# A change to a kernel

A Trainium2 kernel in Tile. Each change is traced through the code before it is run; then its result is given, and at the end why.

## The inputs

From the reference program:

~~~python
D_MODEL = 1024
BATCH = 1
SEQ = 256
DEPTH = 1
BLOCK = 128
EPS = 1e-6
MLA_HEADS = 8
MLA_NOPE = 64
MLA_ROPE = 32
MLA_V = 64
MLA_KV_RANK = 256
ROPE_THETA = 10000.0
DIL_PATTERNS = ((128, 1), (512, 4), (2048, 16))
N_DIL_GROUPS = 3
DIL_HEADS = 8
DIL_HEAD_DIM = 64
N_EXPERT_GROUPS = 4
EXPERTS_PER_GROUP = 8
N_EXPERTS = N_EXPERT_GROUPS * EXPERTS_PER_GROUP
TOP_K_EXPERT = 2
D_FF_EXPERT = 256
MLA_Q_COLS = MLA_HEADS * (MLA_NOPE + MLA_ROPE)
DIL_COLS = 3 * N_DIL_GROUPS * DIL_HEADS * DIL_HEAD_DIM
GATE_COLS = 2 * D_MODEL
IN_COLS = MLA_Q_COLS + MLA_KV_RANK + MLA_ROPE + DIL_COLS + GATE_COLS
DEPTH_2 = 2
HEAD_DIM = 128
MOBA_HEADS = 4
RET_HEADS = 4
MOBA_BLOCK = 256
MOBA_TOPK = 3
MOBA_QCHUNK = 32
RET_CHUNK = 128
CONV_WIDTH = 3
PEER_HEADS = 8
PEER_NKEYS = 128
PEER_NEXPERTS = PEER_NKEYS * PEER_NKEYS
PEER_TOPK = 16
PEER_DKEY = 256
PEER_TOKCHUNK = 128
N_EVEN = (DEPTH_2 + 1) // 2
N_ODD = DEPTH_2 // 2
MOBA_W = MOBA_HEADS * HEAD_DIM
RET_W = RET_HEADS * HEAD_DIM
def setup_inputs(seed=0):
    out = dict(first_inputs(seed))
    for name, value in second_inputs(seed + 1).items():
        if name != "x":
            out[name + "_2"] = value
    return out
def setup_inputs(seed=0):
    import zlib
    import numpy as np
    out = dict(_drawn_inputs(seed))
    spreads = {}
    factors = {'b_gate': 8.0,
     'q_norm_mla': 5.386,
     'k_norm_mla': 4.509,
     'q_norm_dil': 8.0,
     'b_router_group': 24.736,
     'b_router_expert': 3.621,
     'norm_ffn_2': 5.43,
     'final_norm_2': 8.004}
    for name, (base, spread) in spreads.items():
        noise = np.random.default_rng([zlib.crc32(name.encode()), seed]).standard_normal(out[name].shape)
        drawn = base * np.exp(spread * noise) if base else spread * noise
        out[name] = jnp.asarray(drawn.astype(out[name].dtype))
    for name, factor in factors.items():
        out[name] = (out[name] * factor).astype(out[name].dtype)
    return out
~~~

## The kernel

This version passes the check below. Parts that the changes do not touch are left out, as marked.

~~~python
import math
from contextlib import ExitStack
import numpy as np
import concourse.bass as bass
import concourse.tile as tile
from concourse import mybir
from concourse._compat import with_exitstack
F32 = mybir.dt.float32
F32R = mybir.dt.float32r
F16 = mybir.dt.float16
I32 = mybir.dt.int32
U32 = mybir.dt.uint32
AF = mybir.ActivationFunctionType
OP = mybir.AluOpType
AX = mybir.AxisListType
PSUM = bass.MemoryType.PSUM
T = 256
D = 1024
KD = 8
EPS = 1e-6
NEG = -1e30
GSC = 2.0 ** 14
ROWS = ["norm_attn", "norm_ffn", "mix0", "ffn0", "mix1", "ffn1", "final"]
C_OFF = {}
C_N = 0
def _c(name, n):
    global C_N
    C_OFF[name] = (C_N, n)
    C_N += n
# ... lines 30 to 33 left out
G_OFF = {}
G_N = 0
# ... lines 36 to 41 left out
    def put(name, a):
        o, n = C_OFF[name]
        c[:, o:o + n] = a.reshape(128, n)
# ... lines 45 to 85 left out
def lay_out(i):
    f = {k: np.asarray(v) for k, v in i.items()}
    o = {}
    def tchunks(w):
        M = w.shape[1] // 128
        return w.reshape(KD, 128, M, 128).transpose(2, 1, 0, 3).reshape(M, 128, 1024)
    def nchunks(w):
        C = w.shape[1] // 512
        return w.reshape(4, 2, 128, C, 512).transpose(3, 0, 2, 1, 4).reshape(C * 4, 128, 1024)
    def padcols(w, groups):
        out = np.zeros((w.shape[0], 128 * len(groups)), np.float32)
        for j, (dst, a, b) in enumerate(groups):
            out[:, j * 128 + dst:j * 128 + dst + b - a] = w[:, a:b]
        return out
# ... lines 100 to 121 left out
    def put(name, a):
        of, n = G_OFF[name]
        g[:, of:of + n] = a.reshape(n, 128).T
# ... lines 125 to 158 left out
class Stream:
    def __init__(self, k, ap, base=0):
        self.k, self.ap, self.base = k, ap, base
    def __call__(self, j):
        k = self.k
        raw = k.ring.tile([128, 1024], F32, name="raw", bufs=k.n_raw)
        k.nc.sync.dma_start(raw, self.ap[self.base + j])
        return k.split(raw, "w", k.n_split)
class K:
    def __init__(self, tc, ctx, io, out, stop=None):
        self.tc, self.nc, self.io, self.out, self.stop = tc, tc.nc, io, out, stop
        self.n_raw, self.n_split = 4, 3
        self.ring = ctx.enter_context(tc.tile_pool(name="ring", bufs=1))
        self.keep = ctx.enter_context(tc.tile_pool(name="keep", bufs=1))
        self.ps = ctx.enter_context(tc.tile_pool(name="ps", bufs=1, space=PSUM))
    def split(self, x, tag, bufs=1, pool=None, shape=None):
        pool = pool or self.ring
        shape = shape or list(x.shape)
        hi = pool.tile(shape, F32R, name=tag + "h", bufs=bufs)
        lo = pool.tile(shape, F32R, name=tag + "l", bufs=bufs)
        self.nc.scalar.activation(hi, x, AF.Copy)
        self.nc.vector.tensor_tensor(lo, x, hi.bitcast(F32), op=OP.subtract)
        return hi, lo
    def mm(self):
        return self.ps.tile([128, 512], F32, name="mm", bufs=4)
    def big(self):
        return self.ps.tile([128, 1024], F32, name="big", bufs=2)
    def cst(self, name):
        t, base = self.c[name]
        o, n = C_OFF[name]
        return t[:, o - base:o - base + n]
    def load_consts(self, pool, first, last):
        a, b = C_OFF[first][0], sum(C_OFF[last])
        t = pool.tile([128, b - a], F32, name="c_" + first)
        self.nc.scalar.dma_start(t, self.io["const"][:, a:b])
        for n, (o, w) in C_OFF.items():
            if a <= o < b:
                self.c[n] = (t, a)
    def gain(self, name, j=0, n=1):
        o, _ = G_OFF[name]
        return self.g[:, o + j:o + j + n]
    def setup(self):
        nc, keep = self.nc, self.keep
        self.x = keep.tile([128, KD, T], F32, name="x")
        self.c = {}
        self.g = keep.tile([128, G_N], F32, name="g")
        nc.scalar.dma_start(self.x, self.io["xT"])
        nc.scalar.dma_start(self.g, self.io["gains"])
        self.load_consts(keep, "ident", "iota")
        self.ones = keep.tile([128, 128], F32, name="ones")
        nc.vector.memset(self.ones, 1.0)
        self.eps = keep.tile([128, 1], F32, name="eps")
        nc.vector.memset(self.eps, EPS)
        self.id = self.cst("ident")
        self.xh = keep.tile([128, KD, T], F32R, name="xh")
        self.xl = keep.tile([128, KD, T], F32R, name="xl")
    def rsqrt(self, out, ss, n, tmp):
        self.nc.scalar.activation(tmp, ss, AF.Sqrt, bias=self.eps, scale=1.0 / n)
        self.nc.vector.reciprocal(out, tmp)
    def norm_x(self, name, pool):
        nc = self.nc
        ss = self.mm()
        for k in range(KD):
            sq = pool.tile([128, T], F32, name="sq", bufs=2)
            nc.scalar.activation(sq, self.x[:, k], AF.Square)
            nc.tensor.matmul(ss[:, :T], self.ones, sq, start=k == 0, stop=k == KD - 1)
        sd = pool.tile([128, T], F32, name="nsd")
        r = pool.tile([128, T], F32, name="nr")
        self.rsqrt(r, ss[:, :T], D, sd)
        for k in range(KD):
            xn = pool.tile([128, T], F32, name="xn", bufs=2)
            nc.vector.scalar_tensor_tensor(xn, self.x[:, k], self.gain(name, k), r, op0=OP.mult, op1=OP.mult)
            nc.scalar.activation(self.xh[:, k], xn, AF.Copy)
            nc.vector.tensor_tensor(self.xl[:, k], xn, self.xh[:, k].bitcast(F32), op=OP.subtract)
    def three(self, out, w, x, first, last):
        mm = self.nc.tensor.matmul
        mm(out, w[0], x[0], start=first, stop=False)
        mm(out, w[0], x[1], start=False, stop=False)
        mm(out, w[1], x[0], start=False, stop=last)
    def xpart(self, k):
        return self.xh[:, k], self.xl[:, k]
    def projT(self, out, w, xp=None, nk=KD, w0=0):
        xp = xp or self.xpart
        for k in range(nk):
            s = slice((w0 + k) * 128, (w0 + k + 1) * 128)
            self.three(out, (w[0][:, s], w[1][:, s]), xp(k), k == 0, k == nk - 1)
    def projN(self, stream, j, xp=None):
        xp = xp or self.xpart
        out = [self.mm() for _ in range(2)]
        for c in range(4):
            w = stream(j + c)
            for kk in range(2):
                k = 2 * c + kk
                s = slice(kk * 512, (kk + 1) * 512)
                xh, xl = xp(k)
                for t in range(2):
                    ts = slice(t * 128, (t + 1) * 128)
                    mm = self.nc.tensor.matmul
                    mm(out[t], xh[:, ts], w[0][:, s], start=k == 0, stop=False)
                    mm(out[t], xh[:, ts], w[1][:, s], start=False, stop=False)
                    mm(out[t], xl[:, ts], w[0][:, s], start=False, stop=k == 7)
        return out
    def residual(self, m, psum):
        self.nc.vector.tensor_tensor(self.x[:, m], psum, self.x[:, m], op=OP.add)
    def softmax(self, s, H, n, pool):
        nc = self.nc
        mx = pool.tile([128, H], F32, name="mx", bufs=2)
        nc.vector.tensor_reduce(mx, s, axis=AX.X, op=OP.max)
        nc.vector.tensor_scalar(mx, mx, -1.0, None, op0=OP.mult)
        sm = pool.tile([128, H], F32, name="sm", bufs=2)
        for h in range(H):
            nc.scalar.activation(s[:, h], s[:, h], AF.Exp, bias=mx[:, h:h + 1], accum_out=sm[:, h:h + 1])
        rs = pool.tile([128, H], F32, name="rs", bufs=2)
        nc.vector.reciprocal(rs, sm)
        for h in range(H):
            nc.vector.tensor_scalar(s[:, h], s[:, h], rs[:, h:h + 1], None, op0=OP.mult)
    def causal(self, qT, kT, dq, v, oT, H, dv, pool, scale=None):
        nc = self.nc
        tri = self.cst("tri")
        per = 128 // dv
        for h0 in range(0, H, 2):
            P = []
            for tt in range(2):
                n = 128 * (tt + 1)
                S = self.mm()
# ... lines 284 to 286 left out
                p = pool.tile([128, 2, n], F32, name=f"p{tt}", bufs=2)
                nc.vector.tensor_tensor(p, S[:, :2 * n].rearrange("p (h n) -> p h n", h=2),
                                        tri[:, None, 256 - n:].to_broadcast([128, 2, n]), op=OP.add)
                self.softmax(p, 2, n, pool)
                P.append(p)
            for j in range(2):
                h = h0 + j
                pt = self.mm()
                nc.tensor.transpose(pt[:, 0:128], P[0][:, j], self.id)
                nc.tensor.transpose(pt[:, 128:256], P[1][:, j, 0:128], self.id)
                nc.tensor.transpose(pt[:, 256:384], P[1][:, j, 128:256], self.id)
                pts = pool.tile([128, 384], F32, name="pts", bufs=2)
                nc.scalar.activation(pts, pt[:, :384], AF.Copy)
                if h % per == 0:
                    o = self.mm()
                r = slice((h % per) * dv, (h % per + 1) * dv)
                nc.tensor.matmul(o[r, :T], v(0, h), pts[:, :256], start=True, stop=False)
                nc.tensor.matmul(o[r, 128:T], v(1, h), pts[:, 256:384], start=False, stop=True)
                if h % per == per - 1:
                    nc.scalar.activation(oT(h // per), o[:, :T], AF.Copy)
    def dil_attention(self, qT, kT, v, oT, pool):
        nc = self.nc
        for h in range(8):
            r = slice((h % 2) * 64, (h % 2 + 1) * 64)
            P = []
            slope = 2.0 ** -(h + 1.0)
            for tt in range(2):
                n = 128 * (tt + 1)
                S = self.big()
# ... lines 316 to 318 left out
                p = pool.tile([128, 3 * n], F32, name=f"pd{tt}", bufs=2)
                nc.vector.scalar_tensor_tensor(p, self.cst(f"dist{tt}"), -slope, S[:, :3 * n],
                                               op0=OP.mult, op1=OP.add)
                self.softmax(p[:, None, :], 1, 3 * n, pool)
# ... lines 323 to 325 left out
            for g in range(3):
                pt = self.mm()
                nc.tensor.transpose(pt[:, 0:128], P[0][:, g * 128:(g + 1) * 128], self.id)
                nc.tensor.transpose(pt[:, 128:256], P[1][:, g * 256:g * 256 + 128], self.id)
                nc.tensor.transpose(pt[:, 256:384], P[1][:, g * 256 + 128:g * 256 + 256], self.id)
                pts = pool.tile([128, 384], F32, name="pts", bufs=2)
                nc.scalar.activation(pts, pt[:, :384], AF.Copy)
                c = g * 512 + h * 64
                nc.tensor.matmul(o[r, :T], v[:, 0, c:c + 64], pts[:, :256], start=g == 0, stop=False)
                nc.tensor.matmul(o[r, 128:T], v[:, 1, c:c + 64], pts[:, 256:384], start=False, stop=g == 2)
            if h % 2 == 1:
                nc.scalar.activation(oT[:, h // 2], o[:, :T], AF.Copy)
    def angles(self, pool):
        nc = self.nc
        pi = pool.tile([128, T], I32, name="posi")
# ... lines 341 to 343 left out
        pf = pool.tile([128, T], F32, name="posf")
        nc.vector.tensor_copy(pf, pi)
        ang = pool.tile([128, T], F32, name="ang")
        nc.vector.tensor_scalar(ang, pf, self.cst("freq"), None, op0=OP.mult)
        out = []
        magic = 1.5 * 2.0 ** 23
        for nm, shift in (("mcos", 0.25), ("msin", 0.0)):
            n = pool.tile([128, T], F32, name="turn")
# ... lines 352 to 354 left out
            y = pool.tile([128, T], F32, name="red")
# ... lines 356 to 363 left out
            t = pool.tile([128, T], F32, name=nm)
            nc.scalar.activation(t, y, AF.Sin)
            out.append(t)
        return out
    def block1(self):
        nc, tc = self.nc, self.tc
        st = Stream(self, self.io["wA"])
        with tc.tile_pool(name="b1n", bufs=1) as pool:
            self.norm_x("norm_attn", pool)
        with tc.tile_pool(name="b1", bufs=1) as pool:
            self.load_consts(pool, "ones64", "tri")
            mcos, msin = self.angles(pool)
            sc = pool.tile([128, 4], F32, name="sc")
# ... lines 377 to 381 left out
            sq = pool.tile([128, 2 * T], F32, name="sq2", bufs=2)
# ... lines 383 to 386 left out
            sd = pool.tile([128, 512], F32, name="sd", bufs=2)
            rr = pool.tile([128, 512], F32, name="rr", bufs=2)
            self.rsqrt(rr[:, :T], ss[:, :T], 256, sd[:, :T])
            cn = pool.tile([128, 2, T], F32, name="cn")
            for m in range(2):
                nc.vector.scalar_tensor_tensor(cn[:, m], pc[:, m * T:(m + 1) * T], self.gain("norm_ckv", m),
                                               rr[:, :T], op0=OP.mult, op1=OP.mult)
            ch, cl = self.split(cn, "cn", pool=pool)
            def cpart(k):
                return ch[:, k], cl[:, k]
            pk = self.mm()
            self.projT(pk[:, :T], st(2))
            krow = pool.tile([128, T], F32, name="krow")
            nc.scalar.activation(krow, pk[:, :T], AF.Copy, scale=self.gain("kg"))
            ksq = pool.tile([128, T], F32, name="ksq")
            nc.scalar.activation(ksq, pk[:, :T], AF.Square)
            def rotate(x, n):
                rot = self.mm()
                nc.tensor.matmul(rot[:, :n], self.cst("perm96"), x, start=True, stop=True)
                a = slice(64, 96)
                H = n // T
                xr = x[a].rearrange("p (h t) -> p h t", t=T)
                tmp = pool.tile([128, 512], F32, name="rtmp", bufs=2)
                tr = tmp[a, :n].rearrange("p (h t) -> p h t", t=T)
                nc.vector.tensor_tensor(tr, rot[a, :n].rearrange("p (h t) -> p h t", t=T),
                                        msin[a, None, :].to_broadcast([32, H, T]), op=OP.mult)
                nc.vector.tensor_tensor(xr, xr, mcos[a, None, :].to_broadcast([32, H, T]), op=OP.mult)
                nc.vector.tensor_tensor(xr, xr, tr, op=OP.add)
            rotate(krow, T)
            qT = pool.tile([128, 8, T], F32, name="qT", tag="qT")
            for h in range(0, 8, 2):
# ... lines 418 to 420 left out
                q2 = qT[:, h:h + 2].rearrange("p h t -> p (h t)")
                nc.scalar.activation(q2, pq, AF.Copy, scale=sc[:, 0:1])
                sq = pool.tile([128, 512], F32, name="sq2", bufs=2)
                nc.scalar.activation(sq, pq, AF.Square)
                ss = self.mm()
                nc.tensor.matmul(ss, self.ones, sq, start=True, stop=True)
                sd = pool.tile([128, 512], F32, name="sd", bufs=2)
                rr = pool.tile([128, 512], F32, name="rr", bufs=2)
# ... lines 429 to 431 left out
            kT = pool.tile([128, 8, T], F32, name="kT", tag="kT")
            for h in range(0, 8, 2):
# ... lines 434 to 438 left out
                k2 = kT[:, h:h + 2].rearrange("p h t -> p (h t)")
                nc.scalar.activation(k2, pq, AF.Copy, scale=self.gain("kg"))
                sq = pool.tile([128, 512], F32, name="sq2", bufs=2)
                nc.scalar.activation(sq, pq, AF.Square)
# ... lines 443 to 447 left out
                sd = pool.tile([128, 512], F32, name="sd", bufs=2)
                rr = pool.tile([128, 512], F32, name="rr", bufs=2)
                self.rsqrt(rr, ss, 96, sd)
                nc.vector.tensor_tensor(k2, k2, rr, op=OP.mult)
            vm = pool.tile([128, 2, 512], F32, name="vm")
            w = st(13)
            for t in range(2):
                pv = self.mm()
                ts = slice(t * 128, (t + 1) * 128)
                for k in range(2):
                    s = slice(k * 512, (k + 1) * 512)
                    nc.tensor.matmul(pv, ch[:, k, ts], w[0][:, s], start=k == 0, stop=False)
                    nc.tensor.matmul(pv, ch[:, k, ts], w[1][:, s], start=False, stop=False)
                    nc.tensor.matmul(pv, cl[:, k, ts], w[0][:, s], start=False, stop=k == 1)
                nc.scalar.activation(vm[:, t], pv, AF.Copy)
            o = pool.tile([128, 8, T], F32, name="o")
            self.causal(lambda h: qT[:96, h], lambda h: kT[:96, h], 96,
                        lambda s, h: vm[:, s, h * 64:(h + 1) * 64], lambda j: o[:, j], 8, 64, pool)
            vd = pool.tile([128, 2, 1536], F32, name="vd")
            for c in range(3):
                pv = self.projN(st, 14 + 4 * c)
                for t in range(2):
                    nc.scalar.activation(vd[:, t, c * 512:(c + 1) * 512], pv[t], AF.Copy)
            qd = pool.tile([128, 12, T], F32, name="qd")
            kd = pool.tile([128, 12, T], F32, name="kd")
            for i in range(0, 24, 2):
# ... lines 474 to 478 left out
                sq = pool.tile([128, 512], F32, name="sq2", bufs=2)
                nc.scalar.activation(sq, pq, AF.Square)
                ss = self.mm()
                nc.tensor.matmul(ss, self.cst("ones64"), sq, start=True, stop=True)
                sd = pool.tile([128, 512], F32, name="sd", bufs=2)
                rr = pool.tile([128, 512], F32, name="rr", bufs=2)
# ... lines 485 to 487 left out
            gt = pool.tile([128, 16, T], F32, name="gt")
            for m in range(16):
                pg = self.mm()
                self.projT(pg[:, :T], st(50 + m))
                nc.scalar.activation(gt[:, m], pg[:, :T], AF.Sigmoid, bias=self.gain("b_gate", m))
            self.dil_attention(qd, kd, vd, o[:, 4:], pool)
            if self.stop == "o":
                nc.sync.dma_start(self.out.rearrange("(k p) t -> p k t", p=128), o)
                return True
            oh = pool.tile([128, 8, T], F32R, name="oh", tag="qT")
            ol = pool.tile([128, 8, T], F32R, name="ol", tag="kT")
            for k in range(8):
                nc.scalar.activation(oh[:, k], o[:, k], AF.Copy)
                nc.vector.tensor_tensor(ol[:, k], o[:, k], oh[:, k].bitcast(F32), op=OP.subtract)
            for m in range(8):
                w = st(66 + m)
                pa = self.mm()
                self.projT(pa[:, :T], w, lambda k: (oh[:, k], ol[:, k]), 4, 0)
                self.projT(pa[:, T:], w, lambda k: (oh[:, 4 + k], ol[:, 4 + k]), 4, 4)
                a = pool.tile([128, T], F32, name="ma", bufs=2)
                b = pool.tile([128, T], F32, name="mb", bufs=2)
                nc.vector.tensor_tensor(a, pa[:, :T], gt[:, m], op=OP.mult)
                nc.vector.tensor_tensor(b, pa[:, T:], gt[:, 8 + m], op=OP.mult)
                nc.vector.tensor_tensor(a, a, b, op=OP.add)
                nc.scalar.activation(self.xh[:, m], a, AF.Copy)
                nc.vector.tensor_tensor(self.xl[:, m], a, self.xh[:, m].bitcast(F32), op=OP.subtract)
            for m in range(8):
                po = self.mm()
                self.projT(po[:, :T], st(74 + m))
                self.residual(m, po[:, :T])
    def moe(self):
        nc, tc = self.nc, self.tc
        st = Stream(self, self.io["wM"])
        with tc.tile_pool(name="moe", bufs=1) as pool:
            self.norm_x("norm_ffn", pool)
            wr = pool.tile([128, KD, 36], F32, name="wr")
            nc.scalar.dma_start(wr, self.io["wr"])
            br = pool.tile([128, 36], F32, name="br")
            b = self.io["br"]
            nc.gpsimd.dma_start(br, bass.AP(tensor=b.tensor, offset=b.offset, ap=[[0, 128], [1, 36]]))
            wrh, wrl = self.split(wr, "wr", pool=pool)
            CT = pool.tile([32, T], F32, name="CT")
            for t in range(2):
                ts = slice(t * 128, (t + 1) * 128)
                pl = self.mm()
                for k in range(KD):
                    nc.tensor.matmul(pl[:, :36], self.xh[:, k, ts], wrh[:, k], start=k == 0, stop=False)
                    nc.tensor.matmul(pl[:, :36], self.xh[:, k, ts], wrl[:, k], start=False, stop=False)
                    nc.tensor.matmul(pl[:, :36], self.xl[:, k, ts], wrh[:, k], start=False, stop=k == 7)
                lg = pool.tile([128, 40], F32, name="lg", bufs=2)
                nc.vector.memset(lg[:, 4:8], NEG)
                nc.vector.tensor_tensor(lg[:, 0:4], pl[:, 0:4], br[:, 0:4], op=OP.add)
                nc.vector.tensor_tensor(lg[:, 8:40], pl[:, 4:36], br[:, 4:36], op=OP.add)
                m8 = pool.tile([128, 8], F32, name="m8", bufs=2)
                i8 = pool.tile([128, 8], U32, name="i8", bufs=2)
                nc.vector.max(m8, lg[:, 0:8])
                nc.vector.max_index(i8, m8, lg[:, 0:8])
                w = pool.tile([128, 16], F32, name="rw", bufs=2)
                nc.vector.tensor_scalar(w[:, 0:1], m8[:, 0:1], -1.0, None, op0=OP.mult)
                ex = pool.tile([128, 8], F32, name="ex", bufs=2)
                nc.scalar.activation(ex, lg[:, 0:8], AF.Exp, bias=w[:, 0:1], accum_out=w[:, 1:2])
                nc.vector.tensor_copy(w[:, 2:3], i8[:, 0:1])
                pen = pool.tile([128, 4], F32, name="pen", bufs=2)
                nc.vector.tensor_scalar(pen, self.cst("iota")[:, 0:4], w[:, 2:3], NEG, op0=OP.not_equal, op1=OP.mult)
                el = pool.tile([128, 4, 8], F32, name="el", bufs=2)
                nc.vector.tensor_tensor(el, lg[:, 8:40].rearrange("p (g e) -> p g e", g=4),
                                        pen[:, :, None].to_broadcast([128, 4, 8]), op=OP.add)
                e2 = el.rearrange("p g e -> p (g e)")
                m82 = pool.tile([128, 8], F32, name="m82", bufs=2)
                i82 = pool.tile([128, 8], U32, name="i82", bufs=2)
# ... lines 558 to 564 left out
                nc.vector.tensor_copy(w[:, 11:13], i82[:, 0:2])
                io = self.cst("iota")[:, 0:32]
                c0 = pool.tile([128, 32], F32, name="c0", bufs=2)
                c1 = pool.tile([128, 32], F32, name="c1", bufs=2)
                nc.vector.tensor_scalar(c0, io, w[:, 11:12], w[:, 9:10], op0=OP.is_equal, op1=OP.mult)
                nc.vector.tensor_scalar(c1, io, w[:, 12:13], w[:, 10:11], op0=OP.is_equal, op1=OP.mult)
                nc.vector.tensor_tensor(c0, c0, c1, op=OP.add)
                pt = self.mm()
                nc.tensor.transpose(pt[:32, :128], c0, self.id)
                nc.vector.tensor_copy(CT[:, ts], pt[:32, :128])
            acc = [self.big(), self.big()]
            for e in range(32):
                pc = self.mm()
                nc.tensor.matmul(pc[:, :T], self.id[:32, e:e + 1].to_broadcast([32, 128]), CT, start=True, stop=True)
                cb = pool.tile([128, T], F32, name="cb", bufs=2)
                nc.scalar.activation(cb, pc[:, :T], AF.Copy)
                pg, pu = self.mm(), self.mm()
                for m in range(2):
                    self.projT(pg[:, m * T:(m + 1) * T], st(6 * e + m))
                for m in range(2):
                    self.projT(pu[:, m * T:(m + 1) * T], st(6 * e + 2 + m))
                he = pool.tile([128, 2, T], F32, name="he", bufs=2)
                nc.scalar.activation(he.rearrange("p m t -> p (m t)"), pg, AF.Silu)
                nc.vector.tensor_tensor(he, he, cb[:, None, :].to_broadcast([128, 2, T]), op=OP.mult)
                hf = he.rearrange("p m t -> p (m t)")
                nc.vector.tensor_tensor(hf, hf, pu, op=OP.mult)
                hh = self.split(he, "he", bufs=2, pool=pool)
                for k in range(2):
                    w = st(6 * e + 4 + k)
                    for m in range(8):
                        o = acc[m // 4][:, (m % 4) * T:(m % 4 + 1) * T]
                        s = slice(m * 128, (m + 1) * 128)
                        self.acc3(o, (w[0][:, s], w[1][:, s]), (hh[0][:, k], hh[1][:, k]),
                                  e == 0 and k == 0, e == 31 and k == 1, m)
            for m in range(8):
                self.residual(m, acc[m // 4][:, (m % 4) * T:(m % 4 + 1) * T])
    def acc3(self, out, w, x, first, last, m):
        mm = self.nc.tensor.matmul
        mm(out, w[0], x[0], start=first and m % 2 == 0, stop=False, skip_group_check=True)
        mm(out, w[0], x[1], start=False, stop=False, skip_group_check=True)
        mm(out, w[1], x[0], start=False, stop=last, skip_group_check=True)
    def even(self):
        nc, tc = self.nc, self.tc
        st = Stream(self, self.io["wB"])
        with tc.tile_pool(name="even", bufs=1) as pool:
            self.norm_x("mix0", pool)
            self.load_consts(pool, "tri", "decay")
            cos, sin = self.cst("r2cos"), self.cst("r2sin")
            def rope_heads(name, j0, scale):
                dst = pool.tile([128, 4, T], F32, name=name)
                for h in range(0, 4, 2):
# ... lines 616 to 618 left out
                    raw = pool.tile([128, 512], F32, name="qraw", bufs=2)
                    nc.scalar.activation(raw, pq, AF.Copy, scale=scale)
                    rot = self.mm()
                    nc.tensor.matmul(rot, self.cst("perm128"), raw, start=True, stop=True)
                    tmp = pool.tile([128, 2, T], F32, name="rt", bufs=2)
                    d = dst[:, h:h + 2]
                    nc.vector.tensor_tensor(d, raw.rearrange("p (h t) -> p h t", h=2),
                                            cos[:, None, :].to_broadcast([128, 2, T]), op=OP.mult)
                    nc.vector.tensor_tensor(tmp, rot.rearrange("p (h t) -> p h t", h=2),
                                            sin[:, None, :].to_broadcast([128, 2, T]), op=OP.mult)
                    nc.vector.tensor_tensor(d, d, tmp, op=OP.add)
                return dst
            def values(name, j0):
                dst = pool.tile([128, 2, 512], F32, name=name)
                pv = self.projN(st, j0)
                for t in range(2):
                    nc.scalar.activation(dst[:, t], pv[t], AF.Copy)
                return dst
            sc = 128.0 ** -0.5
            mq = rope_heads("mq", 0, sc)
# ... lines 639 to 643 left out
            sg = pool.tile([128, 4, T], F32, name="sg")
            for h in range(4):
                pg = self.mm()
                self.projT(pg[:, :T], st(24 + h))
                nc.scalar.activation(sg[:, h], pg[:, :T], AF.Silu)
            o = pool.tile([128, 8, T], F32, name="o")
            self.causal(lambda h: mq[:, h], lambda h: mk[:, h], 128,
                        lambda s, h: mv[:, s, h * 128:(h + 1) * 128], lambda j: o[:, j], 4, 128, pool)
            dec = self.cst("decay").rearrange("p (h t) -> p h t", h=4)
            for h in range(4):
                pi = self.mm()
                nc.tensor.matmul(pi[:, :T], rk[:, h, :128], rq[:, h], start=True, stop=True)
                nc.tensor.matmul(pi[:, T:T + 128], rk[:, h, 128:], rq[:, h, 128:], start=True, stop=True)
                inn = pool.tile([128, 384], F32, name="inn", bufs=2)
                nc.vector.tensor_tensor(inn[:, :T], pi[:, :T], dec[:, h], op=OP.mult)
                nc.vector.tensor_tensor(inn[:, T:], pi[:, T:T + 128], dec[:, h, :128], op=OP.mult)
                po = self.mm()
                hs = slice(h * 128, (h + 1) * 128)
                nc.tensor.matmul(po[:, :T], rv[:, 0, hs], inn[:, :T], start=True, stop=False)
                nc.tensor.matmul(po[:, 128:T], rv[:, 1, hs], inn[:, T:], start=False, stop=True)
                sq = pool.tile([128, T], F32, name="rsq", bufs=2)
# ... lines 665 to 668 left out
                sd = pool.tile([128, T], F32, name="rsd", bufs=2)
                r = pool.tile([128, T], F32, name="rr", bufs=2)
                self.rsqrt(r, ss[:, :T], 128, sd)
                nc.vector.tensor_tensor(o[:, 4 + h], o[:, 4 + h], r, op=OP.mult)
            for m in range(8):
                nc.scalar.activation(self.xh[:, m], o[:, m], AF.Copy)
                nc.vector.tensor_tensor(self.xl[:, m], o[:, m], self.xh[:, m].bitcast(F32), op=OP.subtract)
            for m in range(8):
                po = self.mm()
                self.projT(po[:, :T], st(28 + m))
                self.residual(m, po[:, :T])
    def odd(self):
        nc, tc = self.nc, self.tc
        st = Stream(self, self.io["wC"])
        with tc.tile_pool(name="odd", bufs=1) as pool:
            self.norm_x("mix1", pool)
            y = pool.tile([128, KD, T], F32, name="y")
            for m in range(8):
# ... lines 687 to 690 left out
                cg = pool.tile([128, T], F32, name="cg", bufs=2)
                nc.scalar.activation(cg, pa[:, :T], AF.Copy)
                u = pool.tile([128, T + 2], F32, name="u", bufs=2)
                nc.vector.memset(u[:, :2], 0.0)
                nc.vector.tensor_tensor(u[:, 2:], pa[:, T:], cg, op=OP.mult)
                t = pool.tile([128, T], F32, name="ct", bufs=2)
# ... lines 697 to 700 left out
            for m in range(8):
                nc.scalar.activation(self.xh[:, m], y[:, m], AF.Copy)
                nc.vector.tensor_tensor(self.xl[:, m], y[:, m], self.xh[:, m].bitcast(F32), op=OP.subtract)
            for m in range(8):
                po = self.mm()
                self.projT(po[:, :T], st(24 + m))
                self.residual(m, po[:, :T])
    def peer(self, l):
        nc, tc = self.nc, self.tc
        wq = Stream(self, self.io["wQ"], 16 * l)
        su = Stream(self, self.io["wU"], 128 * l)
        sv = Stream(self, self.io["wV"], 128 * l)
        with tc.tile_pool(name="pn", bufs=1) as pool:
            self.norm_x(f"ffn{l}", pool)
        with ExitStack() as ctx:
            pool = ctx.enter_context(tc.tile_pool(name="peer", bufs=1))
            i1T = pool.tile([128, T], F32, name="i1T")
            i2T = pool.tile([128, T], F32, name="i2T")
            ghi = pool.tile([128, T], F32, name="ghi")
            glo = pool.tile([128, T], F32, name="glo")
            io16 = pool.tile([128, 128], F16, name="io16")
            nc.vector.tensor_copy(io16, self.cst("iota"))
            B = [pool.tile([128, 64, T], F32, name="B0"), None]
            def u_pair(i):
                ph = self.mm()
                for j in range(2):
                    self.projT(ph[:, j * T:(j + 1) * T], su(i + j))
                nc.scalar.activation(B[i // 64][:, i % 64:i % 64 + 2].rearrange("p i t -> p (i t)"), ph, AF.Gelu)
            def g_group(hf, t0):
                pg = self.mm()
                io1 = io16[:, hf * 64:(hf + 1) * 64]
                for j in range(8):
                    t = t0 + j
                    o2 = rp.tile([128, 128], F16, name="o2", bufs=4)
                    nc.vector.tensor_scalar(o2, io16, i2T[:, t:t + 1], None, op0=OP.is_equal)
                    oh = rp.tile([128, 2, 64], F16, name="oh", bufs=4)
                    for q, gg in enumerate((ghi, glo)):
                        nc.vector.tensor_scalar(oh[:, q], io1, i1T[:, t:t + 1], gg[:, t:t + 1],
                                                op0=OP.is_equal, op1=OP.mult)
                    for q in range(2):
                        nc.tensor.matmul(pg[:, j * 64:(j + 1) * 64], o2, oh[:, q], start=q == 0, stop=q == 1)
                b = B[hf][:, :, t0:t0 + 8]
                nc.vector.scalar_tensor_tensor(b, pg.rearrange("p (t i) -> p i t", t=8), 1.0 / GSC, b,
                                               op0=OP.mult, op1=OP.mult)
            acc = None
            def v_block(i):
                w = sv(i)
                bb = self.split(B[i // 64][:, i % 64], "wb", bufs=2, pool=rp)
                for m in range(8):
                    s = slice(m * 128, (m + 1) * 128)
                    self.acc3(acc[m // 4][:, (m % 4) * T:(m % 4 + 1) * T], (w[0][:, s], w[1][:, s]), bb,
                              i == 0, i == 127, m)
            with tc.tile_pool(name="route", bufs=1) as rp:
                self.routing(l, wq, rp, i1T, i2T, ghi, glo)
                for i in range(0, 64, 2):
                    u_pair(i)
            rp = ctx.enter_context(tc.tile_pool(name="peer2", bufs=1))
            B[1] = rp.tile([128, 64, T], F32, name="B1")
            for i in range(0, 64, 2):
                u_pair(64 + i)
                g_group(0, 4 * i)
            acc = [self.big(), self.big()]
            for i in range(0, 64, 2):
                v_block(i)
                v_block(i + 1)
                g_group(1, 4 * i)
            for i in range(64, 128):
                v_block(i)
            for m in range(8):
                self.residual(m, acc[m // 4][:, (m % 4) * T:(m % 4 + 1) * T])
    def routing(self, l, wq, rp, i1T, i2T, ghi, glo):
        nc = self.nc
        val = rp.tile([128, 2, 2, 8, 16], F32, name="val")
        idx = rp.tile([128, 2, 2, 8, 16], U32, name="idx")
        top = rp.tile([128, 2, 8, 16], F32, name="top")
        pos = rp.tile([128, 2, 8, 16], U32, name="pos")
        def top16(src, v, i, n):
            nc.vector.max(v[:, 0:8], src)
            nc.vector.max_index(i[:, 0:8], v[:, 0:8], src)
            s2 = rp.tile([128, n], F32, name=f"s2_{n}", bufs=2)
            nc.vector.match_replace(s2, v[:, 0:8], src, -3.0e38)
            nc.vector.max(v[:, 8:16], s2)
            nc.vector.max_index(i[:, 8:16], v[:, 8:16], s2)
        for h in range(8):
            if h % 4 == 0:
                sk = rp.tile([128, 8, 128], F32, name="sk", bufs=1)
                nc.scalar.dma_start(sk, self.io["sk"][l, :, 2 * h:2 * h + 8])
            S = self.mm().rearrange("p (t q n) -> p t q n", t=2, q=2)
            for p in range(2):
                pq = self.mm()
                self.projT(pq[:, :T], wq(2 * h + p))
                q = rp.tile([128, T], F32, name="q", bufs=2)
                nc.scalar.activation(q, pq[:, :T], AF.Copy)
                for t in range(2):
                    nc.tensor.matmul(S[:, t, p], q[:, t * 128:(t + 1) * 128], sk[:, (2 * h + p) % 8],
                                     start=True, stop=True)
            Ss = rp.tile([128, 2, 2, 128], F32, name="Ss", bufs=2)
            nc.scalar.activation(Ss, S, AF.Copy)
            for t in range(2):
                for p in range(2):
                    top16(Ss[:, t, p], val[:, t, p, h], idx[:, t, p, h], 128)
            cand = rp.tile([128, 2, 16, 16], F32, name="cand", bufs=2)
            for t in range(2):
                nc.vector.tensor_tensor(cand[:, t], val[:, t, 0, h, :, None].to_broadcast([128, 16, 16]),
                                        val[:, t, 1, h, None, :].to_broadcast([128, 16, 16]), op=OP.add)
                top16(cand[:, t].rearrange("p a b -> p (a b)"), top[:, t, h], pos[:, t, h], 256)
        top_f = top.rearrange("p t h k -> p (t h) k")
        gt = rp.tile([128, 16, 16], F32, name="gts")
        nc.vector.tensor_tensor(gt, top_f, top_f[:, :, 0:1].to_broadcast([128, 16, 16]), op=OP.subtract)
        nc.scalar.activation(gt, gt, AF.Exp)
        sm = rp.tile([128, 16], F32, name="gsm")
        nc.vector.tensor_reduce(sm, gt, axis=AX.X, op=OP.add)
        nc.vector.reciprocal(sm, sm)
        nc.vector.tensor_tensor(gt, gt, sm[:, :, None].to_broadcast([128, 16, 16]), op=OP.mult)
        ab = rp.tile([128, 2, 256], U32, name="ab")
        pf = pos.rearrange("p t h k -> p (t h k)")
        nc.vector.tensor_scalar(ab[:, 0], pf, 4, None, op0=OP.logical_shift_right)
        nc.vector.tensor_scalar(ab[:, 1], pf, 15, None, op0=OP.bitwise_and)
        abf = rp.tile([128, 2, 2, 8, 16], F32, name="abf")
        nc.vector.tensor_copy(abf.rearrange("p q t h k -> p q (t h k)"), ab)
        idf = rp.tile([128, 2, 2, 8, 16], F32, name="idf")
        nc.vector.tensor_copy(idf, idx)
        sel = rp.tile([128, 2, 2, 128], F32, name="sel")
        for t in range(2):
            for p in range(2):
                for h2 in range(2):
                    hs = slice(h2 * 4, h2 * 4 + 4)
                    eq = rp.tile([128, 4, 16, 16], F32, name="eq", bufs=2)
                    nc.vector.tensor_tensor(eq, abf[:, p, t, hs, :, None].to_broadcast([128, 4, 16, 16]),
                                            self.cst("iota")[:, None, None, 0:16].to_broadcast([128, 4, 16, 16]),
                                            op=OP.is_equal)
                    nc.gpsimd.tensor_tensor(eq, eq, idf[:, t, p, hs, None, :].to_broadcast([128, 4, 16, 16]),
                                            op=OP.mult)
                    nc.vector.tensor_reduce(sel[:, t, p, h2 * 64:h2 * 64 + 64].rearrange("p (h k) -> p h k", h=4),
                                            eq, axis=AX.X, op=OP.add)
        for t in range(2):
            ts = slice(t * 128, (t + 1) * 128)
            pt = self.mm()
            for j, src in enumerate((sel[:, t, 0], sel[:, t, 1],
                                     gt[:, 8 * t:8 * t + 8].rearrange("p h k -> p (h k)"))):
                nc.tensor.transpose(pt[:, j * 128:(j + 1) * 128], src, self.id)
            nc.vector.tensor_copy(i1T[:, ts], pt[:, 0:128])
            nc.vector.tensor_copy(i2T[:, ts], pt[:, 128:256])
            g16 = rp.tile([128, 128], F16, name="g16", bufs=2)
            nc.vector.tensor_scalar(g16, pt[:, 256:384], GSC, None, op0=OP.mult)
            nc.vector.tensor_copy(ghi[:, ts], g16)
            nc.vector.scalar_tensor_tensor(glo[:, ts], pt[:, 256:384], GSC, ghi[:, ts], op0=OP.mult, op1=OP.subtract)
    def final(self):
        nc, tc = self.nc, self.tc
        with tc.tile_pool(name="fin", bufs=1) as pool:
            ss = self.mm()
            for k in range(KD):
                sq = pool.tile([128, T], F32, name="sq", bufs=2)
                nc.scalar.activation(sq, self.x[:, k], AF.Square)
                nc.tensor.matmul(ss[:, :T], self.ones, sq, start=k == 0, stop=k == KD - 1)
            sd = pool.tile([128, T], F32, name="fsd")
            r = pool.tile([128, T], F32, name="fr")
            self.rsqrt(r, ss[:, :T], D, sd)
            o = self.out.rearrange("(k p) t -> p k t", p=128)
            for k in range(KD):
                y = pool.tile([128, T], F32, name="y", bufs=3)
                nc.vector.scalar_tensor_tensor(y, self.x[:, k], self.gain("final", k), r, op0=OP.mult, op1=OP.mult)
                nc.sync.dma_start(o[:, k], y)
@with_exitstack
def body(ctx, tc, io, out, phases=("block1", "moe", "even", "peer0", "odd", "peer1", "final"), stop=None):
    k = K(tc, ctx, io, out, stop)
    k.setup()
    for p in phases:
        if p.startswith("peer"):
            k.peer(int(p[4]))
        elif getattr(k, p)():
            return
    if "final" not in phases:
        k.nc.sync.dma_start(out.rearrange("(k p) t -> p k t", p=128), k.x)
def kernel(**inputs):
    import concourse.bacc as _bacc
    from concourse.bass_utils import run_bass_kernel_spmd as _run
    arrays = lay_out(inputs)
    nc = _bacc.Bacc("TRN2", target_bir_lowering=False, num_devices=1)
    io = {n: nc.dram_tensor(f"in_{n}", a.shape, mybir.dt.from_np(a.dtype), kind="ExternalInput").ap()
          for n, a in arrays.items()}
    out = nc.dram_tensor("out_0_dram", (D, T), F32, kind="ExternalOutput").ap()
    with tile.TileContext(nc) as tc:
        body(tc, io, out)
    r = _run(nc, [{f"in_{n}": a for n, a in arrays.items()}], core_ids=[0])
    return np.ascontiguousarray(r.results[0]["out_0_dram"].T)[None]
~~~

## The check

Each version is built for the chip and then run in the instruction-level simulator with its race detector on. The run must end, and the outputs must be finite and agree with the reference within bounds. A version can fail by a data race, a semaphore race, a deadlock, NaN or inf, wrong values, a read of memory that it has not written, or a refusal by the build. The simulator fills memory that was never written with NaN and refuses most reads of bytes that still belong to an earlier tile. Tile gives a tile its slot at its first write; tiles of one tag take their slots in the order in which the code first writes them, while other ready work may be reordered; a deadlock over slots is found when the kernel is built.

## Change 1, to the kernel above

~~~diff
--- before.py
+++ after.py
@@ -714,12 +714,9 @@
             self.norm_x(f"ffn{l}", pool)
         with ExitStack() as ctx:
             pool = ctx.enter_context(tc.tile_pool(name="peer", bufs=1))
-            i1T = pool.tile([128, T], F32, name="i1T")
-            i2T = pool.tile([128, T], F32, name="i2T")
-            ghi = pool.tile([128, T], F32, name="ghi")
-            glo = pool.tile([128, T], F32, name="glo")
-            io16 = pool.tile([128, 128], F16, name="io16")
-            nc.vector.tensor_copy(io16, self.cst("iota"))
+            pr = {n: pool.tile([128, T], F16, name=n) for n in ("i1", "i2", "gh", "gl")}
+            io16 = pool.tile([128, 128, 4], F16, name="io16")
+            nc.vector.tensor_copy(io16, self.cst("iota")[:, :, None].to_broadcast([128, 128, 4]))
             B = [pool.tile([128, 64, T], F32, name="B0"), None]
             def u_pair(i):
                 ph = self.mm()
@@ -728,32 +725,41 @@
                 nc.scalar.activation(B[i // 64][:, i % 64:i % 64 + 2].rearrange("p i t -> p (i t)"), ph, AF.Gelu)
             def g_group(hf, t0):
                 pg = self.mm()
-                io1 = io16[:, hf * 64:(hf + 1) * 64]
+                def of(n, w):
+                    return pr[n][:, t0:t0 + 8].rearrange("p (a b) -> p a b", b=4)[:, :, None, :] \
+                        .to_broadcast([128, 2, w, 4])
+                o2 = rp.tile([128, 2, 128, 4], F16, name="o2", bufs=3)
+                nc.vector.tensor_tensor(o2, io16[:, None].to_broadcast([128, 2, 128, 4]), of("i2", 128), op=OP.is_equal)
+                o1 = rp.tile([128, 2, 64, 4], F16, name="o1", bufs=2)
+                nc.vector.tensor_tensor(o1, io16[:, None, hf * 64:(hf + 1) * 64].to_broadcast([128, 2, 64, 4]),
+                                        of("i1", 64), op=OP.is_equal)
+                oh = rp.tile([128, 2, 2, 64, 4], F16, name="oh", bufs=3)
+                for q, gg in enumerate(("gh", "gl")):
+                    nc.vector.tensor_tensor(oh[:, q], o1, of(gg, 64), op=OP.mult)
                 for j in range(8):
-                    t = t0 + j
-                    o2 = rp.tile([128, 128], F16, name="o2", bufs=4)
-                    nc.vector.tensor_scalar(o2, io16, i2T[:, t:t + 1], None, op0=OP.is_equal)
-                    oh = rp.tile([128, 2, 64], F16, name="oh", bufs=4)
-                    for q, gg in enumerate((ghi, glo)):
-                        nc.vector.tensor_scalar(oh[:, q], io1, i1T[:, t:t + 1], gg[:, t:t + 1],
-                                                op0=OP.is_equal, op1=OP.mult)
                     for q in range(2):
-                        nc.tensor.matmul(pg[:, j * 64:(j + 1) * 64], o2, oh[:, q], start=q == 0, stop=q == 1)
+                        nc.tensor.matmul(pg[:, j * 64:(j + 1) * 64], o2[:, j // 4, :, j % 4],
+                                         oh[:, q, j // 4, :, j % 4], start=q == 0, stop=q == 1)
                 b = B[hf][:, :, t0:t0 + 8]
                 nc.vector.scalar_tensor_tensor(b, pg.rearrange("p (t i) -> p i t", t=8), 1.0 / GSC, b,
                                                op0=OP.mult, op1=OP.mult)
             acc = None
-            def v_block(i):
-                w = sv(i)
-                bb = self.split(B[i // 64][:, i % 64], "wb", bufs=2, pool=rp)
-                for m in range(8):
-                    s = slice(m * 128, (m + 1) * 128)
-                    self.acc3(acc[m // 4][:, (m % 4) * T:(m % 4 + 1) * T], (w[0][:, s], w[1][:, s]), bb,
-                              i == 0, i == 127, m)
+            def v_pair(i0):
+                bb = self.split(B[i0 // 64][:, i0 % 64:i0 % 64 + 2], "wb", bufs=2, pool=rp)
+                for i in (i0, i0 + 1):
+                    w = sv(i)
+                    for m in range(8):
+                        s = slice(m * 128, (m + 1) * 128)
+                        self.acc3(acc[m // 4][:, (m % 4) * T:(m % 4 + 1) * T], (w[0][:, s], w[1][:, s]),
+                                  (bb[0][:, i - i0], bb[1][:, i - i0]), i == 0, i == 127, m)
             with tc.tile_pool(name="route", bufs=1) as rp:
-                self.routing(l, wq, rp, i1T, i2T, ghi, glo)
+                r = self.routing(l, wq, rp, pr)
                 for i in range(0, 64, 2):
+                    if i % 6 == 0:
+                        next(r, None)
                     u_pair(i)
+                for _ in r:
+                    pass
             rp = ctx.enter_context(tc.tile_pool(name="peer2", bufs=1))
             B[1] = rp.tile([128, 64, T], F32, name="B1")
             for i in range(0, 64, 2):
@@ -761,14 +767,13 @@
                 g_group(0, 4 * i)
             acc = [self.big(), self.big()]
             for i in range(0, 64, 2):
-                v_block(i)
-                v_block(i + 1)
+                v_pair(i)
                 g_group(1, 4 * i)
-            for i in range(64, 128):
-                v_block(i)
+            for i in range(64, 128, 2):
+                v_pair(i)
             for m in range(8):
                 self.residual(m, acc[m // 4][:, (m % 4) * T:(m % 4 + 1) * T])
-    def routing(self, l, wq, rp, i1T, i2T, ghi, glo):
+    def routing(self, l, wq, rp, pr):
         nc = self.nc
         val = rp.tile([128, 2, 2, 8, 16], F32, name="val")
         idx = rp.tile([128, 2, 2, 8, 16], U32, name="idx")
@@ -804,6 +809,7 @@
                 nc.vector.tensor_tensor(cand[:, t], val[:, t, 0, h, :, None].to_broadcast([128, 16, 16]),
                                         val[:, t, 1, h, None, :].to_broadcast([128, 16, 16]), op=OP.add)
                 top16(cand[:, t].rearrange("p a b -> p (a b)"), top[:, t, h], pos[:, t, h], 256)
+            yield
         top_f = top.rearrange("p t h k -> p (t h) k")
         gt = rp.tile([128, 16, 16], F32, name="gts")
         nc.vector.tensor_tensor(gt, top_f, top_f[:, :, 0:1].to_broadcast([128, 16, 16]), op=OP.subtract)
@@ -839,12 +845,11 @@
             for j, src in enumerate((sel[:, t, 0], sel[:, t, 1],
                                      gt[:, 8 * t:8 * t + 8].rearrange("p h k -> p (h k)"))):
                 nc.tensor.transpose(pt[:, j * 128:(j + 1) * 128], src, self.id)
-            nc.vector.tensor_copy(i1T[:, ts], pt[:, 0:128])
-            nc.vector.tensor_copy(i2T[:, ts], pt[:, 128:256])
-            g16 = rp.tile([128, 128], F16, name="g16", bufs=2)
-            nc.vector.tensor_scalar(g16, pt[:, 256:384], GSC, None, op0=OP.mult)
-            nc.vector.tensor_copy(ghi[:, ts], g16)
-            nc.vector.scalar_tensor_tensor(glo[:, ts], pt[:, 256:384], GSC, ghi[:, ts], op0=OP.mult, op1=OP.subtract)
+            nc.vector.tensor_copy(pr["i1"][:, ts], pt[:, 0:128])
+            nc.vector.tensor_copy(pr["i2"][:, ts], pt[:, 128:256])
+            nc.vector.tensor_scalar(pr["gh"][:, ts], pt[:, 256:384], GSC, None, op0=OP.mult)
+            nc.vector.scalar_tensor_tensor(pr["gl"][:, ts], pt[:, 256:384], GSC, pr["gh"][:, ts],
+                                           op0=OP.mult, op1=OP.subtract)
     def final(self):
         nc, tc = self.nc, self.tc
         with tc.tile_pool(name="fin", bufs=1) as pool:
~~~

### Trace

1. The diff, hunk by hunk.
 - Tables: `i1T, i2T, ghi, glo` ([128,256] F32) become `pr["i1"|"i2"|"gh"|"gl"]` in F16; `io16` grows from [128,128] to [128,128,4] F16, filled by a broadcast copy of `iota`.
 - `g_group`: 8 × 3 `tensor_scalar` ops become four `tensor_tensor` ops on `o2` [128,2,128,4] (bufs 3), `o1` [128,2,64,4] (bufs 2), `oh` [128,2,2,64,4] (bufs 3); matmul operands become stride-4 slices.
 - `v_block` becomes `v_pair`: `split` on [128,2,T], tags `wbh`/`wbl`, bufs 2.
 - `routing` becomes a generator with a `yield` per head, interleaved with `u_pair`; its tail writes `pr`.

2. Tags of the table tiles. `pool.tile([128, T], F16, name=n)` sits in a dict comprehension. Could all four share one slot of a bufs=1 pool, by a tag taken from a variable? The names passed are "i1", "i2", "gh", "gl", four different strings, and the code elsewhere relies on name as identity: `name=f"p{tt}"` in `causal`, `name=f"s2_{n}"` in `top16`, and `dst = pool.tile([128, 4, T], F32, name=name)` in `rope_heads`, where several results live together in a bufs=1 pool. Four slots result.

3. Values in F16. Indices run 0..127, exact in F16. `gh` was previously F16-rounded through `g16` and then widened; now the F16 is kept, the same value. `gl` = p·GSC − gh was F32 in `glo`, then multiplied by the one-hot and written to F16 `oh`. So it was rounded to F16 anyway; the new code rounds earlier. The product with 1.0 or 0.0 adds nothing. gh is at most 16384, below the F16 maximum 65504. Residuals are at most half an F16 ulp (4 at 8192 to 16384), well represented. The numbers agree.

4. `scalar_tensor_tensor(pr["gl"][:, ts], pt[:, 256:384], GSC, pr["gh"][:, ts], ...)`: one PSUM input, one SBUF F16 input, F16 SBUF output. The Trainium skill's PSUM page allows one PSUM tensor input for VectorE, and this has one. VectorE computes in FP32 and converts on load, so the subtraction happens before rounding. `gh` is written by the line before it.

5. `io16` fill: `self.cst("iota")` is [128,128] by its old use with `io16` [128,128]; `[:, :, None].to_broadcast([128,128,4])` gives steps 1, 0. Output [128,128,4] dense. All 512 elements are written, io16[p,n,b] = n.

6. `of(n, w)`: `pr[n][:, t0:t0+8]` → [128, 2, 4] with t = 4a + b; `[:, :, None, :]` → [128,2,1,4] → broadcast [128,2,w,4]. Dims: partition, a step 4, w step 0, b step 1. Is a 4-dim pattern legal for the two-tensor op? The scalar-operand page names a layout of three 3-D patterns, and a partition plus three free dims fits that. The printed `eq` op in `routing` also uses [128,4,16,16] operands with zero steps. `io16[:, None].to_broadcast([128,2,128,4])` has free steps 0, 4, 1; for hf=1, `io16[:, None, 64:128]` starts at element 256 and keeps the absolute indices 64..127. `io16[:, None, hf*64:...]` leaves the trailing 4 whole: [128,1,64,4]. `oh[:, q]` is [128,2,64,4], matching `o1`.

7. Matmul operands. `o2[:, j // 4, :, j % 4]` is [128,128] with step 4 elements, F16; `oh[:, q, j // 4, :, j % 4]` is [128,64], step 4. For j=0: a=0,b=0, token t0. j=5: a=1,b=1, token t0+5. j=7: t0+7. Output `pg[:, j*64:(j+1)*64]`. Is a stride legal for the stationary operand? The tensor page's fast-weight constraint admits column steps up to 1,024 elements, so step 4 is allowed. `start=q == 0` clears the bank bits per j, but each j's pair is finished before the next begins and its columns are never accumulated again, so the data survives.

8. PSUM rotation. `mm` has 4 one-bank slots and `big` 2 two-bank slots, total 8. In `routing` a head takes `S`, then `pq` twice; `S` is released after `nc.scalar.activation(Ss, S, AF.Copy)`, before the `yield`. Nothing in PSUM is held across a yield, so `u_pair` cannot starve on it.

9. Generator schedule. `i % 6 == 0` for even i in 0..62: i = 0, 6, ..., 60, giving 11 calls. Heads use calls 1 to 8 (i=0..42). Call 9 (i=48) runs the tail to the end; calls 10 and 11 return the default None. `for _ in r` then yields nothing. Tail code thus runs, and `pr` is entirely written (t=0,1 cover columns 0..255) before the first `g_group`. Does the generator's `rp` rebind? `rp` inside `routing` is its own parameter, so later rebinding in `peer` is harmless. The tail finishes inside the `with route` block.

10. Shared ring order. `wq` and `su` both draw from `ring` tags `raw`, `wh`, `wl`. Each call loads, splits, and is consumed by the following `projT`. Head 0: wq(0), wq(1), then su(0), su(1). Every `w` is dead after its projection; no ring tile is held across a yield. `sk` (bufs=1) is made at h=0 and h=4; heads 0..3 finish reading before the h=4 load is traced. `sk` is held across yields, but `u_pair` does not need its tag.

11. `v_pair`: `B[i0//64][:, i0%64:i0%64+2]` → [128,2,256]; split shape follows `x.shape`. At i0=62 it takes 62:64 of B0; i0=64 takes 0:2 of B1; i0=126 takes 62:64. `bb[0][:, i-i0]` is [128,256]. Starts: i==0 only for i0=0; stop at i==127. Do V reads of B1 precede its gating? i=64 follows all `g_group(1, 0..248)`. And B0's last gate was `g_group(0, 4*62=248)`, covering 248..255 before `acc` begins. `mm` for `g_group` remains separate from `big`.

12. Space in `peer2`, per partition. Old: `o2` 4×256 = 1024, `oh` 4×256 = 1024, `wbh`+`wbl` 4×1024 = 4096; sum 6144. New: `o2` 2048×3 = 6144, `o1` 1024×2 = 2048, `oh` 2048×3 = 6144, `wb` 4×2048 = 8192; sum 22528. Growth 16384. In `peer`: tables fall 4096 to 2048, `io16` rises 256 to 1024; net −1280. Overall +15104 bytes. Totals: B0 and B1 65536 each, 131072. Ring: raw 4×4096, w 2×3×4096, 40960. Keep: x, xh, xl 3×8192 = 24576; ones 512; eps padded at most 128; g and the constants `ident`..`iota` whose widths are in omitted lines.

13. Sum: 131072 + 40960 + 24576 + 640 + 22528 + 3072 = 222848. Does that fit? The SBUF page gives 224 KiB active = 229376, and about 208 KiB = 212992 after the 16 KiB descriptor scratch. The old kernel's same sum is 222848 − 15104 = 207744, plus `g` and kept constants. ident and iota alone add 1024, so at least 208768 before: within 212992 by about 4 KiB. The new sum with those is at least 223872, over the page's 212992 by 10880 bytes.

14. Can the scratch be absent? The kernel issues `nc.gpsimd.dma_start(br, ...)` in `moe`, a software-descriptor DMA, which uses that carveout. Can tiles overlap instead? B0, B1, the ring, keep and all `peer2` tags are in pools open together through `ExitStack`, so their slots coexist. `route` is closed before `peer2` opens, so it does not add. The Trainium skill does not state the limit the builder itself applies beyond the 208 KiB usable; a smaller carveout would leave up to 229376, in which 223872 plus the kept constants could fit.

15. Weighing. The dataflow, rounding, PSUM grouping and generator order all close. What remains is the pool allocation of `peer2`: at least 223872 bytes against about 208 KiB usable, exceeded on every schedule and met at build. The forecast is that the builder refuses the kernel for space, with a lesser chance of a pass if the carveout does not bind.

Verdict before the run: the build refuses it (chance of passing: 36 in 100).

### Result

The version was refused by the build.

~~~text
ValueError: Not enough space for pool "peer2" with 86 kb per partition, max_allocated=0 in MemoryType.SB. There was 74.875 kb per partition left
  Pool allocated at kernel.py:763
  line 889, in kernel: body(tc, io, out)
~~~

## Trying a fix

Steps 12 and 13 found it: `peer2` asks for 64 KiB of `B1` plus 22528 bytes, the message's 86 kb, against 74.875 kb left. A repair must free 11.125 kb; single slots for `o2`, `oh`, `wbh` and `wbl` free 12 and keep every batched operation.

~~~diff
--- before.py
+++ after.py
@@ -729,10 +729,10 @@
                     return pr[n][:, t0:t0 + 8].rearrange("p (a b) -> p a b", b=4)[:, :, None, :] \
                         .to_broadcast([128, 2, w, 4])
-                o2 = rp.tile([128, 2, 128, 4], F16, name="o2", bufs=3)
+                o2 = rp.tile([128, 2, 128, 4], F16, name="o2", bufs=1)
                 nc.vector.tensor_tensor(o2, io16[:, None].to_broadcast([128, 2, 128, 4]), of("i2", 128), op=OP.is_equal)
                 o1 = rp.tile([128, 2, 64, 4], F16, name="o1", bufs=2)
                 nc.vector.tensor_tensor(o1, io16[:, None, hf * 64:(hf + 1) * 64].to_broadcast([128, 2, 64, 4]),
                                         of("i1", 64), op=OP.is_equal)
-                oh = rp.tile([128, 2, 2, 64, 4], F16, name="oh", bufs=3)
+                oh = rp.tile([128, 2, 2, 64, 4], F16, name="oh", bufs=1)
                 for q, gg in enumerate(("gh", "gl")):
                     nc.vector.tensor_tensor(oh[:, q], o1, of(gg, 64), op=OP.mult)
@@ -746,5 +746,5 @@
             acc = None
             def v_pair(i0):
-                bb = self.split(B[i0 // 64][:, i0 % 64:i0 % 64 + 2], "wb", bufs=2, pool=rp)
+                bb = self.split(B[i0 // 64][:, i0 % 64:i0 % 64 + 2], "wb", bufs=1, pool=rp)
                 for i in (i0, i0 + 1):
                     w = sv(i)
~~~

`peer2` becomes 64 + 2 (`o2`) + 2 (`o1`) + 2 (`oh`) + 4 (`wbh`, `wbl`) = 74 kb, within 74.875. Each single slot is last read by matmuls traced before its next first write, so no slot cycle arises. The F16 tables and the generator have not yet run, and a fault there could have been hidden; the traced values and layouts agree, so a pass is likely. Chance of passing: 87 in 100.

The patched version passed the check.

The run confirms that `peer2` now fits and that the hidden F16 tables and generator pass; nothing was run on a chip. The patch cures the fault for the check. It gives up overlap: the next writes of `o2`, `oh`, `wbh` and `wbl` wait for the matmuls that read the last ones, and only `o1` keeps two slots. No run tested one hunk alone; the cuts to `o2`, to `oh` and to `wbh` with `wbl` free 4 kb each, so no two of them reach the 11.125 kb.

## Why change 1 failed

Each tag reserves its tile's bytes times `bufs` for as long as its pool is open, as the code's pools and the message show. `B0`, the ring and `keep` are still open when `peer2` opens. Before the change that pool held 65536 + 1024 + 1024 + 4096 = 71680 bytes, 70 KiB, so it fitted.

On a chip. The build refuses this version, so no program exists and nothing reaches a chip.

The trace in hindsight. The forecast was right. Steps 12 and 13 decided it, and their numbers 22528, 222848, 207744, 15104 and 10880 hold when recounted.

The refusal settles the doubt of step 14, whether a larger limit would admit the kernel: it does not. The space left, 76672 bytes, taken from about 212,800 usable gives about 136,100 in use before `peer2`. The printed tiles plus `ident` and `iota` give 135808, so a few hundred bytes would remain for what is left out. That match makes 208 KiB the likely limit.

The total omitted `g` and any other kept constants, whose left-out widths step 12 named, so it was a lower bound, and step 15 held back only for the carveout. The PSUM and generator order, which steps 8 and 9 closed, stand in the patched version too, and it passes.

To carry over. When a change batches work into wider tiles in a pool that stays open beside large resident tiles, add up bytes times `bufs` for every tag of that pool and compare the sum with what the other open pools leave.
